# A change to a kernel

A Trainium2 kernel in raw Bass. Each change is traced through the code before it is run; then its result is given, and at the end why.

## The inputs

From the reference program:

~~~python
D_MODEL = 1024
BATCH = 1
SEQ = 128
DEPTH = 2
DEC_BATCH = 1
DEC_SEQ = 256
PAST_LEN = 128
GRID_W = 64
HEAD_DIM = 64
DIFF_HEADS = 4
GQA_HEADS = 8
GQA_KV_HEADS = 2
GQA_GROUP = GQA_HEADS // GQA_KV_HEADS
DIFF_WIDTH = DIFF_HEADS * 2 * HEAD_DIM
GQA_WIDTH = GQA_HEADS * HEAD_DIM
KV_WIDTH = GQA_KV_HEADS * HEAD_DIM
MIX_WIDTH = DIFF_WIDTH + GQA_WIDTH
IN_COLS = 3 * DIFF_WIDTH + GQA_WIDTH + 2 * KV_WIDTH
IN_SPLITS = (DIFF_WIDTH, 2 * DIFF_WIDTH, 3 * DIFF_WIDTH,
             3 * DIFF_WIDTH + GQA_WIDTH, 3 * DIFF_WIDTH + GQA_WIDTH + KV_WIDTH)
D_FF = 2816
N_EXPERTS = 8
TOP_K = 2
N_DENSE = (DEPTH + 1) // 2
N_MOE = DEPTH // 2
Q_BLOCK = 128
ROPE_THETA = 10000.0
EPS = 1e-6
DEEPNORM_ALPHA = (2 * DEPTH) ** 0.25
DEEPNORM_BETA = (8 * DEPTH) ** -0.25
kernel_name = "hybrid_diffusion_diffattn_gqa_moe_step"
~~~

The reference program's inputs, by name, type and shape:

~~~text
x_prompt: float32 [1, 128, 1024]
x_sample: float32 [1, 256, 1024]
cache_a_k: float32 [1, 2, 128, 4, 2, 64]
cache_a_v: float32 [1, 2, 128, 4, 128]
cache_b_k: float32 [1, 2, 128, 2, 64]
cache_b_v: float32 [1, 2, 128, 2, 64]
c: float32 [1, 1024]
c_ctx: float32 [1024]
w_ada: float32 [2, 1024, 6144]
b_ada: float32 [2, 6144]
w_in: float32 [2, 1024, 2304]
w_out: float32 [2, 1024, 1024]
diff_lambda: float32 [2, 4, 64]
diff_subln: float32 [2, 128]
qk_norm_gain: float32 [2, 2, 64]
ln_gain: float32 [2, 2, 1024]
ln_bias: float32 [2, 2, 1024]
w_ffn_gate: float32 [1, 1024, 2816]
w_ffn_up: float32 [1, 1024, 2816]
w_ffn_down: float32 [1, 2816, 1024]
w_router: float32 [1, 1024, 8]
w_moe_gate: float32 [1, 8, 1024, 2816]
w_moe_up: float32 [1, 8, 1024, 2816]
w_moe_down: float32 [1, 8, 2816, 1024]
~~~

## The kernel

This version passes the check below. Parts that the changes do not touch are left out, as marked.

~~~python
import math
from contextlib import ExitStack
import numpy as np
import concourse.bass as bass
from concourse import mybir
F32 = mybir.dt.float32
F32R = mybir.dt.float32r
I32 = mybir.dt.int32
ALU = mybir.AluOpType
ACT = mybir.ActivationFunctionType
AX = mybir.AxisListType.X
P = 128
D = 1024
KD = D // P
# ... lines 15 to 25 left out
NCH = F // FC
# ... lines 27 to 31 left out
TOKENS = NT * P
# ... lines 33 to 42 left out
C_ID, C_UP, C_ONES = 0, 128, 256
# ... lines 44 to 63 left out
LOADS = 4
# ... lines 65 to 67 left out
STEPS = 33
HELD = 4
# ... lines 70 to 77 left out
RESTS = 22
# ... lines 79 to 83 left out
def blocks_of(groups, tail, partner):
# ... lines 85 to 87 left out
    if partner:
        out.append((partner, WIDEST, 2 * groups + (tail > 0), 1))
    return out
def steps_of(blocks, paired):
    out = []
    for n, (at, sc, role) in enumerate(supers_of(paired)):
# ... lines 94 to 99 left out
        out += first + small + halves[0][len(first):] + [q for half in halves[1:] for q in half]
    return out
def is_split(ng):
    return ng in (1, 2)
# ... lines 104 to 176 left out
VARIANTS = SINGLES + [(groups, tail, partner) for groups in (1, 2) for tail in range(3) for partner in (1, 2)]
# ... lines 178 to 216 left out
def build(nc, x_prompt, x_sample, cache_a_k, cache_a_v, cache_b_k, cache_b_v, c, c_ctx, w_ada,
# ... lines 218 to 221 left out
    with ctx:
# ... lines 223 to 228 left out
        def sem(name):
            return ctx.enter_context(nc.semaphore(name))
# ... lines 231 to 252 left out
        hT, hT_parts = sb_two("hT", [P, KD, TOKENS])
# ... lines 254 to 266 left out
        lam_exp = sb("lam_exp", [P, 2])
# ... lines 268 to 335 left out
        hT_hi = o_parts[:, :, :].rearrange("p i d -> p (i d)")[:, 0:2 * D].rearrange("p (k t) -> p k t", k=KD)
# ... lines 337 to 341 left out
        mixed_end = hT[:, :, :].rearrange("p k t -> p (k t)")[:, 0:D]
# ... lines 343 to 345 left out
        before = small[:, 7 * NE * NE:8 * NE * NE].rearrange("p (a e) -> p a e", a=NE)
# ... lines 347 to 353 left out
        y_sb = qkv_flat[:, 4096:4096 + HELD * D].rearrange("p (b d) -> p b d", b=HELD)
        y_ctx, y_cond = y_sb, hT[:, :, :].rearrange("p k t -> p (k t)").rearrange("p (b d) -> p b d", b=3)
# ... lines 356 to 361 left out
        ps = ctx.enter_context(nc.psum_tensor("ps", [P, 8, 512], F32))
        ident = cst[:, C_ID:C_ID + P]
# ... lines 364 to 405 left out
        hidT_mm = sem("hidT_mm")
        hidT_copied = sem("hidT_copied")
        hidT_rest = sem("hidT_rest")
# ... lines 409 to 423 left out
        sched_ready = sem("sched_ready")
        hTok_mm = sem("hTok_mm")
        hTok_copied = sem("hTok_copied")
        slots_ready = sem("slots_ready")
        pick_ready = sem("pick_ready")
        table_cleared = sem("table_cleared")
        rows_scattered = sem("rows_scattered")
        x_stored = sem("x_stored")
        x_back = sem("x_back")
        rows_landed = sem("rows_landed")
        base_turned = sem("base_turned")
# ... lines 435 to 441 stand in the diff
        d_freed = sem("d_freed")
        y_mm = sem("y_mm")
        y_act = sem("y_act")
        y_dve = sem("y_dve")
        folded = sem("folded")
        hT_hi_ready = sem("hT_hi_ready")
        hT_lo_ready = sem("hT_lo_ready")
        sub_hi = sem("sub_hi")
        sub_lo = sem("sub_lo")
        sub_used = sem("sub_used")
        raw_down = sem("raw_down")
# ... lines 453 to 470 left out
        DENSE = NT * NCH
# ... lines 472 to 522 left out
        def parts_at(s):
            return [3] if s == 1 else [4, 5] if s == 2 else [s + 3] if s + 3 < DENSE else []
        def expert_loop(eng, at_top, run):
# ... lines 526 to 530 left out
            ahead = []
            last = len(VARIANTS) - 1
            with nc.body(f"{name}_top", valid_engines=on):
                t = nc.snap(count, min_val=0, max_val=NE - 1)
                variant = eng.value_load(sched[0:1, bass.ds(t + T_KIND, 1)], min_val=0, max_val=last)
                def hint(lo, hi):
                    if lo == hi:
                        ahead.append(eng.mark_branch_hint_location())
# ... lines 539 to 547 left out
                for k in tested[:-1]:
                    eng.br_eq(variant, k, on_true=f"{name}_size{k}", on_false=f"{name}_not{k}").branch_hint(ahead[k])
                    nc.switch_bb(f"{name}_not{k}")
                eng.br(f"{name}_size{tested[-1]}").branch_hint(ahead[tested[-1]])
            for k, (ng, tail, partner) in enumerate(VARIANTS):
                with nc.body(f"{name}_size{k}", valid_engines=on):
                    back = eng.mark_branch_hint_location()
                    top = NE - 2 if partner else NE - 1
                    run(nc.snap(count, min_val=0, max_val=top), ng, tail, partner)
                    nc.regs_alu(count, count, 2 if partner else 1, op=ALU.add)
# ... lines 558 to 563 left out
        def _(sp):
# ... lines 565 to 600 left out
            def freed(t, pos):
# ... lines 602 to 604 left out
                elif pos == GRANULES - 1:
                    sp.wait_ge(y_mm, t * HELD + HELD)
# ... lines 607 to 619 left out
            sp.wait_ge(sched_ready, 1)
# ... lines 621 to 639 left out
        def _(pool):
# ... lines 641 to 713 left out
            pool.wait_ge(rest_turned, NE)
# ... lines 715 to 740 left out
        def _(act):
            def copy_ada_row(l, j):
# ... lines 743 to 752 left out
                act.activation(dst, ps[:, piece_bank(l, j), :], ACT.Copy).then_inc(ada_row_copied, 1)
            def split_proj_weight(l, h):
# ... lines 755 to 765 left out
                act.activation(hi, value, ACT.Copy).then_inc(weight_hi, 1)
            def split_ffn_weight(q):
# ... lines 768 to 778 left out
                act.activation(hi, value, ACT.Copy).then_inc(weight_hi, 1)
# ... lines 780 to 784 left out
            def modulate_tile(l, i):
# ... lines 786 to 789 left out
                for kc in range(KD):
                    src = ps[:, 2 * i + kc // 4, P * (kc % 4):P * (kc % 4) + P]
                    ins = act.activation(hT[:, kc, P * i:P * i + P], src, ACT.Identity, bias=mod[:, 2 * s, kc, cd:cd + 1],
# ... lines 793 to 795 left out
                act.activation(hi[:, :, P * i:P * i + P], hT[:, :, P * i:P * i + P], ACT.Copy).then_inc(input_hi, 1)
            def modulate(l, which):
                h = l
                hi = None if which else proj_in_hi
                for kc in range(KD):
                    if kc % 2:
                        if hi is not None:
                            act.wait_ge(hT_dve, 4 * h + kc // 2 + 1)
                            act.activation(hi[:, kc, :], hT[:, kc, :], ACT.Copy).then_inc(input_hi, 1)
# ... lines 805 to 808 left out
                    act.activation(hT[:, kc, 0:P], ps[:, b, 0:P], ACT.Identity,
                                   bias=mod[:, 2 * which, kc, 0:1], scale=mod[:, 2 * which + 1, kc, 0:1])
                    act.activation(hT[:, kc, P:TOKENS], ps[:, b, P:TOKENS], ACT.Identity,
                                   bias=mod[:, 2 * which, kc, 1:2],
                                   scale=mod[:, 2 * which + 1, kc, 1:2]).then_inc(hT_act, 1)
                    if hi is not None:
                        act.wait_ge(hT_act, 4 * h + kc // 2 + 1)
                        act.activation(hi[:, kc, :], hT[:, kc, :], ACT.Copy).then_inc(input_hi, 1)
            def copy_qkv(l, place):
                n = ORDER[place]
                c0, w = PIECE_COLS[n]
                for i in range(NT):
# ... lines 821 to 826 left out
                    act.activation(dst, src, ACT.Copy).then_inc(qkv_copied, 1)
            def copy_qt(l, gs):
                for g in gs:
# ... lines 830 to 836 left out
                    act.activation(dst, ps[:, 4 + g % 4, 0:P * m].rearrange("p (h t) -> p h t", h=m),
                                   ACT.Copy).then_inc(qt_copied, 1)
# ... lines 839 to 850 left out
            def copy_pT(l, v):
# ... lines 852 to 858 left out
                act.activation(pT[:, v % 2, cc, 0:nk], ps[:, 4 + cc, 0:nk], ACT.Copy).then_inc(pT_act, 1)
            def copy_second_gate(l):
                for k in range(12, 16):
# ... lines 862 to 865 left out
                    act.activation(gate[:, k4 % 2, 512 * (k4 // 2):512 * (k4 // 2) + 512],
                                   ps[:, 6 + k % 2 if l else k4, :], ACT.Copy).then_inc(ada_exp_copied, 1)
            def copy_hiddenT(s, k, w):
                act.wait_ge(hidT_mm, s + 1)
                dst = (hidT_hi if w == FC else hidT)[:, k % 2, :, :].rearrange("p f t -> p (f t)")[:, 0:w]
                act.activation(dst, ps[:, 6 + k % 2, 0:w], ACT.Copy).then_inc(hidT_copied, 1)
            def silu(s, k, w):
                act.wait_ge(gu_mm, s + 1)
                act.activation(sil[:, k % 2, 0:w], ps[:, 6 + k % 2, 0:w], ACT.Silu).then_inc(sil_ready, 1)
            act.wait_ge(cond_loaded, 32)
            act.wait_ge(pads_cleared, 2)
            act.activation(cond[:, :, 0:2], cond_raw[:, :, :].rearrange("p a k -> p k a"), ACT.Silu).then_inc(silu_done, 1)
            for l in range(DEPTH):
# ... lines 879 to 891 left out
                act.activation(lam_exp[:, :], lam_sum[:, :], ACT.Exp).then_inc(lam_exps, 1)
# ... lines 893 to 912 left out
                for i in range(NT):
                    for hf in range(2):
                        act.wait_ge(oT_mm, 6 * l + 2 * i + hf + 1)
                        act.activation(proj_in_hi[:, 4 * hf:4 * hf + 4, P * i:P * i + P],
                                       ps[:, 2 * i + hf, :].rearrange("p (k t) -> p k t", k=4),
                                       ACT.Copy).then_inc(input_hi, 1)
# ... lines 919 to 927 left out
                else:
                    silu(0, 0, FC)
                    split_ffn_weight(2)
                    for s in range(1, DENSE + 1):
# ... lines 932 to 936 left out
                        if s < DENSE:
                            silu(s, s, FC)
                        if s == DENSE - 1:
# ... lines 940 to 945 left out
            for n, k in enumerate(HALF_ORDER):
                act.wait_ge(hTok_mm, n + 1)
                act.activation(h_rows[:, k // 2, 512 * (k % 2):512 * (k % 2) + 512], ps[:, 1 + k, :],
                               ACT.Copy).then_inc(hTok_copied, 1)
# ... lines 950 to 952 left out
            def load_row_block(at, tall, p0, i):
                act.dma_start(x[p0:p0 + tall, i, :], h_table[at, :]).then_inc(rows_landed, 16)
# ... lines 955 to 961 left out
            def base_columns(n):
                act.wait_ge(base_turned, n)
                act.activation(hT[:, 0:4, 0:P], ps[:, 6, :].rearrange("p (k t) -> p k t", k=4), ACT.Copy).then_inc(base_act, 1)
# ... lines 965 to 967 left out
            act.wait_ge(xT_mm, 16).then_inc(rows_landed, 16)
            load_row_block(slice(P, 2 * P), P, 0, 1)
            load_row_block(slice(2 * P, TOKENS), P, 0, 2)
            act.wait_ge(xT_mm, 16).then_inc(rows_landed, 16)
            act.wait_ge(rows_cleared, 16 * -(-ROWS_MAX // P))
            act.wait_ge(sched_ready, 1).then_inc(rows_out, STORES)
            act.wait_ge(sched_ready, 1).then_inc(y_act, HELD)
            def expert(t, ng, tail, partner):
                turns = 2 if partner else 1
                s0 = t * STEPS + DENSE
                blocks = blocks_of(ng, tail, partner)
                steps = steps_of(blocks, partner > 0)
                _, ends = ends_of(steps, blocks)
                def counted_to(k):
                    return 1 if k < len(steps) - 1 else 1 + turns * STEPS - len(steps)
                def silu_step(k):
                    _, _, sc, b, _ = steps[k]
                    rows, f = step_shape(sc, blocks[b][0])
                    act.wait_ge(gu_mm, s0 + (k + 1))
                    act.activation(hid_e[0:rows, k % 2, 0:f], ps[0:rows, 6 + k % 2, 0:f], ACT.Silu).then_inc(
                        sil_ready, counted_to(k))
                def copy_turned(k):
                    _, _, sc, b, _ = steps[k]
                    _, n = step_shape(sc, blocks[b][0])
                    dst = hidT_hi_e if k in in_parts else hidT_e
                    act.wait_ge(hidT_mm, s0 + (k + 1))
                    act.activation(dst[:, k % 2, 0:n], ps[:, 6 + k % 2, 0:n], ACT.Copy).then_inc(
                        hidT_copied, counted_to(k))
                in_parts = split_steps(steps, blocks) if is_split(ng) else []
                subs = subs_of(steps, blocks)[0] if is_split(ng) else []
                seen = set()
                def split_high(i):
                    pos, raw = sub_view(ring, subs[i])
                    if pos not in seen:
                        seen.add(pos)
                        act.wait_ge(ring_landed[pos % GRANULES], t * 32 + 32 * (pos // GRANULES + 1))
                    if i == 0:
                        act.wait_ge(rows_out, t * STORES + STORES)
                    if i >= HI_SLOTS:
                        act.wait_ge(sub_used, t * SUBS + (i - HI_SLOTS + 1))
                    act.activation(hi_slots[i % HI_SLOTS].rearrange("p (q f) -> p q f", q=4), raw, ACT.Copy).then_inc(
                        sub_hi, 1 if i < len(subs) - 1 else 1 + turns * SUBS - len(subs))
                def subs_before(k):
# ... lines 1011 to 1018 stand in the diff
                    if k:
                        copy_turned(k - 1)
                    if k < len(steps):
                        ahead = subs_before(k + 1)
                        early = ahead[:2] if len(ahead) > 2 else []
                        for i in early:
                            split_high(i)
                        silu_step(k)
                        if k == 2 and partner:
                            act.wait_ge(rest_turned, t + 1)
                            act.wait_ge(rows_landed, t * (16 * LOADS) + 16 * LOADS)
                            act.wait_ge(rest_turned, t + 1).then_inc(rows_landed, 16 * LOADS)
                            next_rows(t + turns)
                        elif k == 2:
                            with act.If(t < NE - 1):
                                act.wait_ge(rest_turned, t + 1)
                                act.wait_ge(rows_landed, t * (16 * LOADS) + 16 * LOADS)
# ... lines 1036 to 1051 stand in the diff
                act.wait_ge(rows_out, t * STORES + STORES)
                for n, k in enumerate(sorted(ends)):
                    b = ends[k]
                    kind, _, bank, _ = blocks[b]
                    count = 1 if n < len(blocks) - 1 else turns * HELD - len(blocks) + 1
                    act.wait_ge(y_mm, y0 + (n + 1))
                    if kind == 0:
                        ins = act.activation(y_sb[:, b, 0:512], ps[:, bank, :], ACT.Copy)
                    elif kind == 2:
                        ins = act.activation(y_sb[0:64, b, 0:512], ps[0:64, bank, :], ACT.Copy)
                    else:
                        ins = act.activation(y_sb[0:32, b, 0:256], ps[0:32, bank, 0:256], ACT.Copy)
                    ins.then_inc(y_act, count)
                def store_rows():
                    act.wait_ge(y_act, t * HELD + HELD * (turns + 1))
                    act.wait_ge(y_dve, t * HELD + HELD * (turns + 1))
# ... lines 1068 to 1071 left out
                        act.dma_start(y_rows[bass.ds(row, tall), :], y_sb[0:tall, b, :]).then_inc(rows_out, 16)
                        left -= 16
                    if left:
                        act.wait_ge(y_act, t * HELD + HELD * (turns + 1)).then_inc(rows_out, left)
                if partner:
                    store_rows()
                else:
                    with act.If(t < NE - 1):
                        store_rows()
                    with act.If(t == NE - 1):
                        for b in range(len(blocks)):
                            act.wait_ge(pick_turned, b + 1)
# ... lines 1084 to 1101 stand in the diff
                act.activation(x[:, i, :], ps[:, 2 * i:2 * i + 2, :].rearrange("p a n -> p (a n)"), ACT.Identity,
                               bias=shift[:, i:i + 1], scale=rstd[:, i:i + 1]).then_inc(normed, 1)
        @block.vector
        def _(dve):
            chain = [0]
            n_rstd = [0]
            def link(ins):
                chain[0] += 1
                ins.then_inc(dve_step, 1)
                dve.wait_ge(dve_step, chain[0])
            def rstd_of(width, mean_scale, src, meanwhile=lambda: None):
                dve.tensor_scalar(var_in[:, 0:width], src, mean_scale, EPS, ALU.mult, ALU.add).then_inc(var_ready, 1)
# ... lines 1114 to 1137 left out
            def tile_rest(l, i):
                part = (slice(None), slice(None), slice(P * i, P * i + P))
                input_rest(hT_parts[part], hT[part], (proj_in_hi if l else ffn_in_hi)[part])
            def modulate(l, which):
# ... lines 1142 to 1144 left out
                for kc in range(1, KD, 2):
                    dve.wait_ge(xT_mm, 8 * h + kc + 1)
                    b = 4 + kc % 2
                    dve.tensor_scalar(hT[:, kc, 0:P], ps[:, b, 0:P], mod[:, 2 * which + 1, kc, 0:1],
                                      mod[:, 2 * which, kc, 0:1], ALU.mult, ALU.add)
                    dve.tensor_scalar(hT[:, kc, P:TOKENS], ps[:, b, P:TOKENS], mod[:, 2 * which + 1, kc, 1:2],
                                      mod[:, 2 * which, kc, 1:2], ALU.mult, ALU.add).then_inc(hT_dve, 1)
                    if hi is not None:
                        for q in ([0] if kc == 1 else [kc - 2, kc - 1]):
                            input_rest(hT_parts[:, q, :], hT[:, q, :], hi[:, q, :])
                if hi is not None:
                    input_rest(hT_parts[:, KD - 1, :], hT[:, KD - 1, :], hi[:, KD - 1, :])
# ... lines 1157 to 1194 left out
            def lam(l):
# ... lines 1196 to 1202 left out
                link(dve.tensor_tensor(neg_lam[:, :], lam_exp[:, 1:2], lam_exp[:, 0:1], ALU.subtract))
# ... lines 1204 to 1309 left out
            for l in range(DEPTH):
# ... lines 1311 to 1368 left out
                else:
                    ffn_mul(0, 0, FC)
                    weight_rest(*ffn_part(2))
                    for s in range(1, DENSE + 1):
                        if s:
                            dve.wait_ge(hidT_copied, s)
                            b = (s - 1) % 2
                            dve.tensor_tensor(hidT_lo[:, b, :, :],
                                              ps[:, 6 + b, 0:FC].rearrange("p (f t) -> p f t", f=2),
                                              hidT_hi[:, b, :, :].bitcast(F32), ALU.subtract).then_inc(hidT_rest, 1)
# ... lines 1379 to 1382 left out
                        if s == DENSE - 1:
                            dense_norm([0])
                        if s < DENSE:
# ... lines 1386 to 1415 left out
            def base_columns(n):
                dve.wait_ge(base_turned, n)
                dve.tensor_copy(hT[:, 4:8, 0:P], ps[:, 7, :].rearrange("p (k t) -> p k t", k=4)).then_inc(base_dve, 1)
# ... lines 1419 to 1521 left out
            dve.tensor_copy(sched[:, :], table_f[:, :, :].rearrange("p a n -> p (a n)")).then_inc(sched_ready, 1)
# ... lines 1523 to 1540 left out
            dve.wait_ge(sched_ready, 1).then_inc(y_dve, HELD)
# ... lines 1542 to 1548 left out
            def fold(m):
                i, late = divmod(m, 2)
                dve.wait_ge(x_back, 16)
                dve.wait_ge(early_landed[m], 16)
                dve.scalar_tensor_tensor(out=early_rows, in0=early_rows,
                                         scalar=gate_late[:, i:i + 1] if late else row_gate[:, 0, i:i + 1],
                                         in1=gate[:, min(i, 1), :], op0=ALU.mult, op1=ALU.mult).then_inc(folded, 1)
                dve.wait_ge(folded, 2 * m + 1)
                dve.scalar_tensor_tensor(out=x[:, i, :], in0=x[:, i, :], scalar=1.0 if late else ALPHA, in1=early_rows,
                                         op0=ALU.mult, op1=ALU.add).then_inc(folded, 1)
            def picks_by_token(blocks):
                dve.wait_ge(hidT_copied, DENSE + NE * STEPS)
# ... lines 1561 to 1568 left out
            def gated_rows(blocks):
                dve.wait_ge(y_act, HELD * (NE + 1))
                dve.wait_ge(y_dve, HELD * (NE + 1))
# ... lines 1572 to 1576 left out
            def expert(t, ng, tail, partner):
                turns = 2 if partner else 1
                s0 = t * STEPS + DENSE
                blocks = blocks_of(ng, tail, partner)
                steps = steps_of(blocks, partner > 0)
                _, ends = ends_of(steps, blocks)
                in_parts = split_steps(steps, blocks) if is_split(ng) else []
                subs = subs_of(steps, blocks)[0] if is_split(ng) else []
                raw_gate_up, raw_downs, _ = raw_steps(steps, blocks)
                waited = set()
                def split_low(i):
                    _, raw = sub_view(ring, subs[i])
                    low = part_view(ring_parts, subs[i])
                    kind, _, n, _, _, _, _ = subs[i]
                    if (kind, n) not in waited:
                        waited.add((kind, n))
                        if kind == "gu" and n in raw_gate_up:
                            dve.wait_ge(gu_mm, s0 + (raw_gate_up[n] + 1))
                        if kind == "d" and n in raw_downs:
                            dve.wait_ge(raw_down, t * RAWS + (raw_downs[n] + 1))
                    dve.wait_ge(sub_hi, t * SUBS + (i + 1))
                    dve.tensor_tensor(low, raw, hi_slots[i % HI_SLOTS].rearrange("p (q f) -> p q f", q=4).bitcast(F32),
                                      ALU.subtract).then_inc(
                                          sub_lo, 1 if i < len(subs) - 1 else 1 + turns * SUBS - len(subs))
                def subs_before(k):
                    return [i for i, sub in enumerate(subs) if sub[1] == k]
                def turned_rest(k):
                    n = step_shape(steps[k][2], 0)[1]
                    dve.wait_ge(hidT_copied, s0 + (k + 1))
                    dve.tensor_tensor(hidT_lo_e[k % 2][:, 0:n], ps[:, 6 + k % 2, 0:n],
                                      hidT_hi_e[:, k % 2, 0:n].bitcast(F32), ALU.subtract).then_inc(
                                          hidT_rest, 1 if k != in_parts[-1] else 1 + turns * RESTS - len(in_parts))
                if subs:
                    dve.wait_ge(hT_hi_ready, t + 1)
                    dve.wait_ge(gu_mm, s0 + 1)
                    dve.tensor_tensor(hT_parts[:, :, 0:P * ng], hT[:, :, 0:P * ng], hT_hi[:, :, 0:P * ng].bitcast(F32),
                                      ALU.subtract).then_inc(hT_lo_ready, turns)
                    for i in subs_before(1):
                        split_low(i)
                else:
                    dve.wait_ge(sched_ready, 1).then_inc(sub_lo, turns * SUBS)
                    dve.wait_ge(sched_ready, 1).then_inc(hidT_rest, turns * RESTS)
                    dve.wait_ge(sched_ready, 1).then_inc(hT_lo_ready, turns)
                for k, (_, _, sc, b, _) in enumerate(steps):
                    rows, f = step_shape(sc, blocks[b][0])
                    if k == 0 and ng:
                        continue
                    if k - 1 in in_parts:
                        turned_rest(k - 1)
                    ahead = subs_before(k + 1)
                    early = ahead[:2] if len(ahead) > 2 else []
                    for i in early:
                        split_low(i)
                    dve.wait_ge(sil_ready, s0 + (k + 1))
# ... lines 1631 to 1643 stand in the diff
                if partner:
                    dve.wait_ge(base_turned, t + 2).then_inc(base_dve, 1)
                    base_columns(t + turns + 1)
                else:
                    with dve.If(t < NE - 1):
                        base_columns(t + turns + 1)
                if partner:
                    dve.wait_ge(rest_turned, t + 2).then_inc(rest_dve, 1)
                if ng == 0:
                    dve.wait_ge(rest_turned, t + 1).then_inc(rest_dve, 1)
                y0 = t * HELD + HELD * (turns - 1)
                dve.wait_ge(rows_out, t * STORES + STORES)
                for n, k in enumerate(sorted(ends)):
                    b = ends[k]
                    kind, _, bank, _ = blocks[b]
                    count = 1 if n < len(blocks) - 1 else turns * HELD - len(blocks) + 1
                    dve.wait_ge(y_mm, y0 + (n + 1))
                    if kind == 0:
                        ins = dve.tensor_copy(y_sb[:, b, 512:1024], ps[:, bank + 1, :])
                    elif kind == 2:
                        ins = dve.tensor_copy(y_sb[0:64, b, 512:1024], ps[64:128, bank, :])
                    else:
                        for c in range(1, 4):
                            ins = dve.tensor_copy(y_sb[0:32, b, 256 * c:256 * c + 256],
                                                  ps[32 * c:32 * c + 32, bank, 0:256])
                    ins.then_inc(y_dve, count)
                if not partner:
                    with dve.If(t == NE - 1):
                        gated_rows(blocks)
# ... lines 1673 to 1681 stand in the diff
            expert_loop(dve, first_product, expert)
            def variance(n):
                i = LAST_ORDER[n]
                dve.wait_ge(token_mm, n + 1)
                for a in range(2):
                    ins = dve.bn_stats(stats[:, a, :], ps[:, 2 * i + a, :])
                link(ins)
                link(dve.bn_aggr(mv_end[:, i, :], stats[:, :, :]))
                dve.tensor_scalar(var_in[:, i:i + 1], mv_end[:, i, 1:2], 1.0, EPS, ALU.mult, ALU.add).then_inc(var_ready, 1)
            def shift_of(i):
                n_rstd[0] += 1
# ... lines 1693 to 1709 left out
        def _(pe):
            def ada_rows(l, j, k, chunks=range(KD)):
                a = 12 * l + j
                if chunks[0] == 0:
# ... lines 1714 to 1716 left out
                    elif l and j < 4:
                        pe.wait_ge(hidT_rest, DENSE)
# ... lines 1719 to 1729 left out
            def ada_expand(l, k):
# ... lines 1731 to 1736 left out
                else:
                    half, cd = k % 4 // 2, k % 2
                    if k < 8:
                        pe.wait_ge(ada_row_copied, 12 * l + 4 + half + 1)
                        row = ada_row[:, :]
                    else:
                        pe.wait_ge(ada_row_copied, 12 * l + 12)
                        row = gate2_rows[:, half, :]
# ... lines 1745 to 1749 left out
            def turn_x_tile(l, i):
# ... lines 1751 to 1753 left out
                for kc in range(KD):
                    ins = pe.transpose(ps[:, 2 * i + kc // 4, P * (kc % 4):P * (kc % 4) + P], x[:, i, P * kc:P * kc + P], ident)
                ins.then_inc(x_turned, 1)
            def turn_x(l, which):
# ... lines 1758 to 1761 left out
                for kc in range(KD):
                    if kc >= 2:
                        pe.wait_ge(hT_dve if kc % 2 else hT_act, 4 * h + kc // 2)
                    for i in range(NT):
                        ins = pe.transpose(ps[:, 4 + kc % 2, P * i:P * i + P], x[:, i, P * kc:P * kc + P], ident)
# ... lines 1767 to 1775 left out
            def logits(kc):
                for i in range(NT):
                    ins = pe.matmul(ps[:, i, 0:NE], hT[:, kc, P * i:P * i + P], w_rt[:, kc, :],
# ... lines 1779 to 1803 left out
            def project(l, n):
# ... lines 1805 to 1810 left out
                for half in range(2):
                    project_half(l, 2 * n + half, [(3 * n + i) % 4 for i in range(NT)],
                                 bank_free if half == 0 else lambda i: None, qkv_mm)
            def turn_qk(l, gs):
                for g in gs:
# ... lines 1816 to 1822 left out
                    for m in range(1 if n in (4, "cb") else 4):
# ... lines 1824 to 1827 left out
                        ins = pe.transpose(ps[:, 4 + g % 4, P * m:P * m + P], src, ident)
# ... lines 1829 to 1839 left out
            def turn_p(l, v):
# ... lines 1841 to 1846 left out
                for cc in range(1 if pr < 4 else 2):
                    for kb in range(1 if i == 0 else 3):
                        ins = pe.transpose(ps[:, 4 + cc, P * kb:P * kb + P],
                                           prob[:, v % 2, cc, P * kb:P * kb + P], ident)
# ... lines 1851 to 1872 left out
            def gate_up(s, half):
                ch, i = divmod(s, NT)
                _, lo, hi = ffn_part(3 * ch + half)
# ... lines 1876 to 1878 left out
                for q in range(4):
                    kc = 4 * half + q
                    ins = split_products(ps[:, 6 + s % 2, :], ffn_in_hi[:, kc, t], hT_parts[:, kc, t], hi[:, q, :],
                                         lo[:, q, :], kc == 0, kc == KD - 1)
                if half:
                    ins.then_inc(gu_mm, 1)
            def turn_hidden(s, k):
                pe.wait_ge(hid_ready, s + 1)
                for f in range(2):
                    ins = pe.transpose(ps[:, 6 + k % 2, P * f:P * f + P], hid[:, k % 2, P * f:P * f + P], ident)
                ins.then_inc(hidT_mm, 1)
            def down(s):
                ch, i = divmod(s, NT)
                lo, hi = [w.rearrange("p (f n) -> p f n", f=2) for w in ffn_part(3 * ch + 2)[1:]]
                pe.wait_ge(hidT_rest, s + 1)
# ... lines 1894 to 1901 left out
            for l in range(DEPTH):
# ... lines 1903 to 1938 left out
                for i in range(NT):
                    for hf in range(2):
                        for m in range(4):
                            ins = pe.transpose(ps[:, 2 * i + hf, P * m:P * m + P],
                                               o[:, i, P * (4 * hf + m):P * (4 * hf + m) + P], ident)
# ... lines 1944 to 1963 left out
                if l == 0:
                    for s in range(DENSE + 1):
                        ch, i = divmod(s, NT)
                        if s < DENSE:
                            if i == 0:
                                pe.wait_ge(weight_lo, PROJ_HALVES + 3 * ch + 2)
                            if s >= 2:
                                pe.wait_ge(hidT_rest, s - 1)
# ... lines 1972 to 1982 left out
                        if s < DENSE:
                            gate_up(s, 1)
                        if s == DENSE - 1:
                            pe.wait_ge(bada_loaded, 32)
                            ada_rows(1, 0, first_gu[1])
                        if s == DENSE:
# ... lines 1989 to 2008 left out
            def turn_back(k):
                i, hf = divmod(k, 2)
                for m in range(4):
                    ins = pe.transpose(ps[:, 1 + k, P * m:P * m + P], hT[:, 4 * hf + m, P * i:P * i + P], ident)
# ... lines 2013 to 2018 left out
                    pe.matmul(ps[:, 0, 32 + NE * i:32 + NE * i + NE], cst[:, C_ONES:C_ONES + P], chosen[:, b, :],
                              start=(b == 0), stop=False)
                pe.matmul(ps[:, 0, 32 + NE * i:32 + NE * i + NE], cst[:, C_UP:C_UP + P], chosen[:, i, :],
                          start=(i == 0), stop=True)
            for i in range(NT):
                ins = pe.matmul(ps[:, 0, 64:64 + NE], cst[:, C_ONES:C_ONES + P], chosen[:, i, :],
                                start=(i == 0), stop=(i == NT - 1))
            ins.then_inc(prefix_mm, 1)
            for k in HALF_ORDER[3:]:
                turn_back(k)
            def turn_rows(i, banks):
# ... lines 2030 to 2035 stand in the diff
                for i in range(NT):
                    ins = pe.matmul(ps[:, 6 + kc // 4, P * (kc % 4):P * (kc % 4) + P], h_rows[:, i, P * kc:P * kc + P],
                                    first_pick[:, i, :], start=(i == 0), stop=(i == NT - 1))
            ins.then_inc(base_turned, 1)
            pe.wait_ge(sched_ready, 1)
            def expert(t, ng, tail, partner):
                turns = 2 if partner else 1
                s0 = t * STEPS + DENSE
                blocks = blocks_of(ng, tail, partner)
                steps = steps_of(blocks, partner > 0)
                starts, ends = ends_of(steps, blocks)
                seen = set()
                in_parts = split_steps(steps, blocks) if is_split(ng) else []
                subs, sub_at = subs_of(steps, blocks) if is_split(ng) else ([], {})
# ... lines 2050 to 2058 left out
                def last_in_parts(k):
                    return blocks[steps[k][3]][1] == P * (ng - 1)
                def gate_up_in_parts(k, half):
# ... lines 2062 to 2065 left out
                    for kc in range(4 * half, 4 * half + 4):
# ... lines 2067 to 2070 left out
                        t_hi, t_lo = hT_hi[:, kc, col:col + P], hT_parts[:, kc, col:col + P]
# ... lines 2072 to 2078 left out
                    if half:
                        ins.then_inc(gu_mm, counted_to(k))
                def down_in_parts(k):
                    n_super, _, sc, b, h = steps[k]
                    bank = blocks[b][2]
                    pe.wait_ge(hidT_rest, DENSE + t * RESTS + (in_parts.index(k) + 1))
# ... lines 2085 to 2103 left out
                    if sc == NSUPER - 1 and partner and last_in_parts(k):
                        ins.then_inc(y_mm, HELD)
                    elif k == max(ends):
                        ins.then_inc(y_mm, HELD)
# ... lines 2108 to 2117 left out
                def counted_to(k):
                    return 1 if k < len(steps) - 1 else 1 + turns * STEPS - len(steps)
                def gate_up_of(k, half):
# ... lines 2121 to 2125 left out
                    frees_first = k == 1 and half == 0 and ends_super(0)
                    bank = 6 + k % 2
                    for kc in range(4 * half, 4 * half + 4):
# ... lines 2129 to 2133 left out
                        if kind == 0:
                            ins = pe.matmul(ps[:, bank, :].rearrange("p (a f) -> p a f", a=2), hT[:, kc, col:col + P],
                                            wt[:, :, FC * h:FC * h + FC], start=st, stop=sp_)
                        elif kind == 2:
                            f = w // 2
                            for j in range(2):
                                ins = pe.matmul(ps[64 * j:64 * j + 64, bank, 0:2 * f].rearrange("p (a f) -> p a f", a=2),
                                                hT[:, kc, col:col + 64], wt[:, :, f * j:f * j + f],
                                                start=st, stop=sp_)
                                first = first or ins
                        else:
                            for j in range(w // P):
                                ins = pe.matmul(ps[32 * j:32 * j + 32, bank, 0:FC].rearrange("p (a f) -> p a f", a=2),
                                                hT[:, kc, col:col + 32], wt[:, :, P * j:P * j + P],
# ... lines 2148 to 2153 left out
                    if half:
                        ins.then_inc(gu_mm, counted_to(k))
                def turn_of(k):
                    _, _, sc, b, _ = steps[k]
                    _, f = step_shape(sc, blocks[b][0])
                    pe.wait_ge(hid_ready, s0 + (k + 1))
                    for q in range(f // P):
                        ins = pe.transpose(ps[:, 6 + k % 2, P * q:P * q + P], hid_e[:, k % 2, P * q:P * q + P], ident)
                    ins.then_inc(hidT_mm, counted_to(k))
                def down_of(k):
# ... lines 2164 to 2166 left out
                    pe.wait_ge(hidT_copied, s0 + (k + 1))
# ... lines 2168 to 2190 left out
                                                wt[:, 256 * n:256 * n + 256], start=st, stop=sp_)
                                if frees and f == fs[0] and n == 0:
                                    ins.then_inc(gu_freed, 1)
                        if r == 1 and sc < NSUPER - 1 and ends_granule(k, f // 2):
                            ins.then_inc(d_freed, 1)
                    if sc == NSUPER - 1 and n_super < len(supers_of(partner > 0)) - 1 and ends_granule(k, 0):
                        ins.then_inc(y_mm, HELD)
                    if in_parts and n_super in raw_downs and blocks[b][3] == 0 and (k or ng > 1):
                        done = raw_downs[n_super] if k else 0
                        ins.then_inc(raw_down, 1 if done < n_raw - 1 else 1 + turns * RAWS - n_raw)
                    if partner and k == max(ends):
# ... lines 2202 to 2210 stand in the diff
                    pe.wait_ge(base_dve, t + 1).then_inc(rest_turned, 1)
                if not in_parts:
                    pe.wait_ge(sched_ready, 1).then_inc(sub_used, turns * SUBS)
                if not in_parts or n_raw == 0:
                    pe.wait_ge(sched_ready, 1).then_inc(raw_down, turns * RAWS)
# ... lines 2216 to 2222 stand in the diff
                    if k == 0:
                        seen.update(gu_granule(0, 0, kc)[0] for kc in range(KD))
                        continue
                    if k in in_parts:
                        gate_up_in_parts(k, 0)
                    elif k < len(steps):
                        gate_up_of(k, 0)
                    if k:
                        turn_of(k - 1)
                    if k in in_parts:
                        gate_up_in_parts(k, 1)
                    elif k < len(steps):
                        gate_up_of(k, 1)
                    if k:
                        if k == 1:
# ... lines 2238 to 2253 stand in the diff
                            down_of(k - 1)
                if not partner:
                    with pe.If(t == NE - 1):
                        rows_of_tokens(blocks)
            def rows_of_tokens(blocks):
                for b in range(len(blocks)):
                    pe.wait_ge(pick_by_token, b + 1)
                    if b == 2:
                        pe.wait_ge(pick_by_slot, 1)
                    for i in range(NT):
                        ins = pe.transpose(ps[:, 6 + b % 2, P * i:P * i + P], by_token[:, P * i:P * i + P], ident)
                    ins.then_inc(pick_turned, 1)
                pe.wait_ge(y_act, HELD * (NE + 1))
                pe.wait_ge(y_dve, HELD * (NE + 1))
                for tiles in ((1, 2), (0,)):
                    for i in tiles:
                        for a in range(2):
                            pe.matmul(ps[:, 2 * i + a, :], ident, x[:, i, 512 * a:512 * a + 512], start=True, stop=False)
# ... lines 2272 to 2282 left out
            def first_step_small(t, kind):
                for kc in range(KD):
                    pos, r = gu_granule(0, 0, kc)
                    if r == 0:
                        pe.wait_ge(ring_landed[pos], t * 32 + 32)
                    wt = half_view(ring, pos, r).rearrange("p (a f) -> p a f", a=2)
                    tall = tail_tokens(kind)
                    f = FS * tall // P
                    for j in range(P // tall):
                        ins = pe.matmul(ps[tall * j:tall * j + tall, 6, 0:2 * f].rearrange("p (a f) -> p a f", a=2),
                                        hT[:, kc, 0:tall], wt[:, :, f * j:f * j + f], start=(kc == 0), stop=(kc == KD - 1))
                    if r == 1 and kc < KD - 1:
                        ins.then_inc(gu_freed, 1)
# ... lines 2296 to 2309 stand in the diff
                        wt = half_view(ring, pos, r).rearrange("p (a f) -> p a f", a=2)
                        ins = pe.matmul(ps[:, 6, :].rearrange("p (a f) -> p a f", a=2), hT[:, kc, 0:P], wt[:, :, 0:FC],
                                        start=(kc == 0), stop=(kc == KD - 1))
                    ins.then_inc(gu_mm, 1)
                with pe.If(variant < 1):
                    pe.wait_ge(base_act, t + 1)
                    pe.wait_ge(base_dve, t + 1)
                    first_step_small(t, 1)
                with pe.If(variant == 1):
                    pe.wait_ge(base_act, t + 1)
                    pe.wait_ge(base_dve, t + 1)
                    first_step_small(t, 2)
# ... lines 2322 to 2344 left out
~~~

## The check

Each version is built for the chip and then run in the instruction-level simulator with its race detector on. The run must end, and the outputs must be finite and agree with the reference within bounds. A version can fail by a data race, a semaphore race, a deadlock, NaN or inf, wrong values, a read of memory that it has not written, or a refusal by the build. The simulator fills memory that was never written with NaN and refuses most reads of bytes that still belong to an earlier tile.

## Change 1, to the kernel above

~~~diff
--- before.py
+++ after.py
@@ -435,7 +435,6 @@
         base_act = sem("base_act")
         base_dve = sem("base_dve")
         rest_turned = sem("rest_turned")
-        rest_act = sem("rest_act")
         rest_dve = sem("rest_dve")
         ring_landed = [sem(f"ring_landed{k}") for k in range(GRANULES)]
         gu_freed = sem("gu_freed")
@@ -1011,8 +1010,6 @@
                     return [i for i, sub in enumerate(subs) if sub[1] == k]
                 if not subs:
                     act.wait_ge(sched_ready, 1).then_inc(sub_hi, turns * SUBS)
-                if turns > (ng > 0):
-                    act.wait_ge(sched_ready, 1).then_inc(hT_hi_ready, turns - (ng > 0))
                 for i in subs_before(1):
                     split_high(i)
                 for k in range(1 if ng else 0, len(steps) + 1):
@@ -1036,16 +1033,14 @@
                                 next_rows(t + turns)
                         for i in ahead[len(early):]:
                             split_high(i)
+                if turns > (ng > 0):
+                    act.wait_ge(hidT_mm, s0 + turns * STEPS).then_inc(hT_hi_ready, turns - (ng > 0))
                 if partner:
                     act.wait_ge(base_turned, t + 2).then_inc(base_act, 1)
                     base_columns(t + turns + 1)
                 else:
                     with act.If(t < NE - 1):
                         base_columns(t + turns + 1)
-                if partner:
-                    act.wait_ge(rest_turned, t + 2).then_inc(rest_act, 1)
-                if ng == 0:
-                    act.wait_ge(rest_turned, t + 1).then_inc(rest_act, 1)
                 rows = [act.value_load(sched[0:1, bass.ds(t + (T_ROW + role), 1)], min_val=0, max_val=ROWS_MAX)
                         for role in range(turns)]
                 y0 = t * HELD + HELD * (turns - 1)
@@ -1084,18 +1079,14 @@
                             act.activation(by_slot[:, b, :], ps[:, 6 + b % 2, 0:NT * P], ACT.Copy).then_inc(pick_by_slot, 1)
             def first_silu(t, variant):
                 with act.If(variant > 1):
-                    act.wait_ge(rest_turned, t + 1)
-                    for q in range(2):
-                        ins = act.activation(hT[:, 0:4, P + P * q:2 * P + P * q],
-                                             ps[:, 2 * q, :].rearrange("p (k t) -> p k t", k=4), ACT.Copy)
-                    ins.then_inc(rest_act, 1)
                     act.wait_ge(base_act, t + 1)
                     act.wait_ge(base_dve, t + 1)
-                    act.wait_ge(rest_act, t + 1)
-                    act.wait_ge(rest_dve, t + 1)
-                    act.activation(hT_hi, hT[:, :, 0:2 * P], ACT.Copy).then_inc(hT_hi_ready, 1)
+                    act.activation(hT_hi[:, :, 0:P], hT[:, :, 0:P], ACT.Copy)
                     act.wait_ge(gu_mm, t * STEPS + (DENSE + 1))
                     act.activation(hid_e[:, 0, 0:FC], ps[:, 6, 0:FC], ACT.Silu).then_inc(sil_ready, 1)
+                    act.wait_ge(rest_dve, t + 1)
+                    act.activation(hT_hi[:, :, P:2 * P], hT[:, :, P:2 * P], ACT.Copy).then_inc(hT_hi_ready, 1)
+            act.activation(lam_exp[:, 0:1], lam_exp[:, 0:1], ACT.Silu)
             expert_loop(act, first_silu, expert)
             for n, i in enumerate(LAST_ORDER):
                 act.wait_ge(shift_ready, n + 1)
@@ -1631,13 +1622,16 @@
                     dve.tensor_tensor(hid_e[0:rows, k % 2, 0:f], hid_e[0:rows, k % 2, 0:f],
                                       ps[0:rows, 6 + k % 2, f:2 * f], ALU.mult).then_inc(
                                           hid_ready, 1 if k < len(steps) - 1 else 1 + turns * STEPS - len(steps))
-                    for i in ahead[len(early):]:
+                    late = ahead[len(early):]
+                    for i in late[:1]:
+                        split_low(i)
+                    if k == len(steps) - 1 and k in in_parts:
+                        turned_rest(k)
+                    for i in late[1:]:
                         split_low(i)
                     if (ng > 0) <= k < 2 * NT + (ng > 0) and not partner:
                         with dve.If(t == NE - 1):
                             fold(k - (ng > 0))
-                if len(steps) - 1 in in_parts:
-                    turned_rest(len(steps) - 1)
                 if not partner:
                     with dve.If(t == NE - 1):
                         picks_by_token(blocks)
@@ -1673,9 +1667,10 @@
             def first_product(t, variant):
                 with dve.If(variant > 1):
                     dve.wait_ge(rest_turned, t + 1)
-                    for q in range(2):
-                        ins = dve.tensor_copy(hT[:, 4:8, P + P * q:2 * P + P * q],
-                                              ps[:, 2 * q + 1, :].rearrange("p (k t) -> p k t", k=4))
+                    for q in range(4):
+                        c = P + P * (q // 2)
+                        ins = dve.tensor_copy(hT[:, 4 * (q % 2):4 * (q % 2) + 4, c:c + P],
+                                              ps[:, q, :].rearrange("p (k t) -> p k t", k=4))
                     ins.then_inc(rest_dve, 1)
                     dve.wait_ge(sil_ready, t * STEPS + (DENSE + 1))
                     dve.tensor_tensor(hid_e[:, 0, 0:FC], hid_e[:, 0, 0:FC], ps[:, 6, FC:2 * FC], ALU.mult).then_inc(hid_ready, 1)
@@ -2030,6 +2025,11 @@
                 for kc in range(KD):
                     ins = pe.transpose(ps[:, banks[kc // 4], P * (kc % 4):P * (kc % 4) + P], x[:, i, P * kc:P * kc + P], ident)
                 return ins
+            def turn_half_rows(i, half):
+                for q in range(4):
+                    kc = 4 * half + q
+                    ins = pe.transpose(ps[:, 6 + half, P * q:P * q + P], x[:, i, P * kc:P * kc + P], ident)
+                return ins
             pe.wait_ge(hTok_copied, 6)
             pe.wait_ge(pick_ready, 1)
             for kc in range(KD):
@@ -2202,9 +2202,16 @@
                         ins.then_inc(y_mm, HELD)
                     elif k in ends and not partner and not in_parts:
                         ins.then_inc(y_mm, 1 if k < max(ends) else HELD - len(blocks) + 1)
+                def hidden_copied():
+                    pe.wait_ge(hidT_copied, s0 + turns * STEPS)
+                    if len(steps) - 1 in in_parts:
+                        pe.wait_ge(hidT_rest, DENSE + (t + turns) * RESTS)
                 def turn_next(n):
                     pe.wait_ge(rows_landed, (n + 1) * (16 * LOADS))
-                    turn_rows(0, (6, 7)).then_inc(base_turned, 1)
+                    spare = len(steps) % 2
+                    turn_half_rows(0, spare)
+                    hidden_copied()
+                    turn_half_rows(0, 1 - spare).then_inc(base_turned, 1)
                 if ng == 0:
                     pe.wait_ge(base_act, t + 1)
                     pe.wait_ge(base_dve, t + 1)
@@ -2216,7 +2223,6 @@
                 for k in range(len(steps) + 1):
                     if k == 1:
                         if ng:
-                            pe.wait_ge(rest_act, t + 1)
                             pe.wait_ge(rest_dve, t + 1)
                     if in_parts and k == in_parts[0]:
                         pe.wait_ge(hT_lo_ready, t + 1)
@@ -2238,16 +2244,14 @@
                             pe.wait_ge(y_act, t * HELD + HELD)
                             pe.wait_ge(y_dve, t * HELD + HELD)
                         if k == len(steps):
-                            pe.wait_ge(hidT_copied, s0 + turns * STEPS)
-                            if k - 1 in in_parts:
-                                pe.wait_ge(hidT_rest, DENSE + (t + turns) * RESTS)
                             if partner:
-                                pe.wait_ge(hidT_copied, s0 + turns * STEPS).then_inc(base_turned, 1)
-                                pe.wait_ge(hidT_copied, s0 + turns * STEPS).then_inc(rest_turned, 1)
+                                pe.wait_ge(sched_ready, 1).then_inc(base_turned, 1)
+                                pe.wait_ge(sched_ready, 1).then_inc(rest_turned, 1)
                                 turn_next(t + turns)
                             else:
                                 with pe.If(t < NE - 1):
                                     turn_next(t + turns)
+                                hidden_copied()
                         if k - 1 in in_parts:
                             down_in_parts(k - 1)
                         else:
@@ -2296,14 +2300,15 @@
                 ins.then_inc(gu_mm, 1)
             def first_step(t, variant):
                 with pe.If(variant > 1):
-                    pe.wait_ge(y_act, t * HELD + HELD)
-                    pe.wait_ge(y_dve, t * HELD + HELD)
-                    pe.wait_ge(rows_landed, t * (16 * LOADS) + 16 * LOADS)
-                    turn_rows(1, (0, 1))
-                    turn_rows(2, (2, 3)).then_inc(rest_turned, 1)
                     pe.wait_ge(base_act, t + 1)
                     pe.wait_ge(base_dve, t + 1)
                     for kc in range(KD):
+                        if kc == KD // 2:
+                            pe.wait_ge(y_act, t * HELD + HELD)
+                            pe.wait_ge(y_dve, t * HELD + HELD)
+                            pe.wait_ge(rows_landed, t * (16 * LOADS) + 16 * LOADS)
+                            turn_rows(1, (0, 1))
+                            turn_rows(2, (2, 3)).then_inc(rest_turned, 1)
                         pos, r = gu_granule(0, 0, kc)
                         if r == 0:
                             pe.wait_ge(ring_landed[pos], t * 32 + 32)
~~~

### Trace

1. Hunks in order.
   - `rest_act` is deleted.
   - Act: the `hT_hi_ready` filler moves from before the step loop to after it, now behind `hidT_mm`. The two `rest_act` fillers go.
   - `first_silu`: Act no longer copies banks 0 and 2 into `hT`. `hT_hi` is written in two halves around the Silu. A one-column Silu on `lam_exp` is added before the loop.
   - DVE `expert`: the last `turned_rest` moves between `late[:1]` and `late[1:]`.
   - `first_product`: DVE evacuates banks 0 to 3.
   - PE: `turn_half_rows` and `hidden_copied` are added. `turn_next` fills one of banks 6 and 7 early. The `rest_act` wait goes. The partner fillers wait only on `sched_ready`.
   - `first_step`: the tile 1 and 2 transposes move between kc 3 and kc 4.

2. `rest_act`. Its printed increments (two fillers, `first_silu`) and waits (`first_silu`, PE at `k == 1`) all go. Left-out lines cannot be inspected for the name. The act-side copies covered `hT[:, 0:4, P:3P]`. In the new DVE loop q=0 takes bank 0 to kc 0-3, columns 128-255; q=1 bank 1 to kc 4-7, same columns; q=2 and q=3 take banks 2 and 3 to columns 256-383. `turn_rows(1, (0, 1))` and `turn_rows(2, (2, 3))` write exactly that layout, so nothing is left stale.

3. `rest_dve` counts. With ng>0, `first_product` gives 1 and a partner adds 1 after `rest_turned, t + 2`; with ng=0 the filler gives 1. The total is `turns` each time. PE waits `rest_dve, t + 1` at k=1 before reading those columns or writing downs into banks 0-3. DVE is now the only reader of those banks, so that one wait covers all of them.

4. Do the early bank 6 matmuls in `first_step` meet another engine? PE waits `base_act, t + 1` and `base_dve, t + 1` first, so both base reads of banks 6 and 7 are complete. The previous expert's y copies may still run, but printed gate/up and turning work uses 6 and 7 while y sits in block banks, `2 * groups + (tail > 0)` for a partner block, at most 5 for groups 1 or 2. Banks 0-3 are touched only after `y_act` and `y_dve` at `t * HELD + HELD`. The accumulation in bank 6 has `start` at kc=0; the transposes between kc 3 and kc 4 go to other banks. By the Trainium skill's PSUM page a `first_mm` clears bits only in its own bank, so the sum survives.

5. Can `first_step` and its peers wait in a ring? PE finishes kc 0-3, waits for y counts issued by the previous expert and for `rows_landed`, loaded at its k=2, then raises `rest_turned`. DVE copies and raises `rest_dve`, then waits for `sil_ready`. PE ends kc 4-7 and raises `gu_mm`; Act does Silu and only then waits `rest_dve, t + 1`. Each wait points at something already issued. No ring.

6. `hT_hi[:, :, 0:P]` is written sooner, without `rest_turned`. Who may still read the old contents? PE's `gate_up_in_parts` of the previous expert, and DVE's subtraction. `base_act, t + 1` follows `base_turned`, raised on PE transposes after every gate/up of that expert; matmuls complete in program order. DVE's read precedes `hT_lo_ready`, awaited by PE before the first split step. Its source columns 0:P are ordered by both base waits.
   For t=0, `base_turned` 1 comes after all earlier printed PE work; other users of `o_parts` in left-out lines cannot be checked.

7. The second half, `hT_hi[:, :, P:2 * P]`, waits `rest_dve, t + 1`, so its input is written. Its completion raises `hT_hi_ready`, and Act's strict FIFO puts the first half before it. The next overwrite of those `hT` columns by `first_product` waits for `rest_turned`, itself behind `y_act` of the expert that read them; this also covers an expert that is not split.

8. The `hT_hi_ready` filler. `hidT_mm` reaches `s0 + turns * STEPS`, because `counted_to` gives (len-1) + 1 + turns*33 - len = turns*33. For a partner: t+1 from the copy, t+2 from the filler. For ng=0: the filler gives t+1. Only Act increments it, and DVE's `t + 1` wait in a partner expert needs only the copy. PE depends on nothing from the filler in that expert, so it cannot stall `hidT_mm`.

9. `turn_next`, with an even length such as 22: `spare` = 0, so `turn_half_rows(0, 0)` writes bank 6 early. The last step 21 used bank 7; step 20 used bank 6. With length 21, `spare` = 1, bank 7, and the last step 20 used bank 6. Is the spare bank drained? At PE iteration len-1, `down_of(len-2)` waits `hidT_copied, s0 + (k + 1)`, or `down_in_parts` waits `hidT_rest` for that step, so Act's copy and DVE's subtraction are finished. The other half follows `hidden_copied()`. Rows kc 0-3 land in 6 and 4-7 in 7, as `base_columns` reads them. The last transpose carries `base_turned`, after the first half in order.

10. For t = 7 the `If` is false, and `hidden_copied()` after it still guards the last down. For a partner, `turn_next` contains the call. Neither arm loses the wait.

11. Partner fillers on `sched_ready` fire earlier. Could they satisfy an older wait? Before k=len PE has passed `rest_dve, t + 1` and the base waits, so level t+1 of both semaphores was already reached by real transposes. The filler makes t+2; the real base makes t+3. Act and DVE `base_columns(t + 3)` still need the transpose. All increments come from PE, in order.

12. The moved `turned_rest`. DVE now blocks on `hidT_copied` before `late[1:]`. Act issues all its `split_high` for that step before `copy_turned(len-1)`. Could one need `sub_used` that depends on a blocked `split_low`? It needs sub i-HI_SLOTS. A sub consumed by the last down cannot be the one, since that down already needed the same `copy_turned`, which follows `split_high` on Act. An earlier sub has its low part issued in an earlier step or as `early`/`late[0]`. PE's `turn_of(len-1)` needs `hid_ready`, already raised. `subs_of` and the SP's ring releases are left out, so a ring release tied to a late low part is not visible. The printed lines give no cycle.
   The `hidT_lo_e` buffer's previous reader, the down of step len-3 or of an earlier step, precedes `turn_of(len-1)` on PE.

13. The `lam_exp` Silu reads bytes written by `ACT.Exp`. DVE's reads of them precede its `sched_ready`, which Act has awaited. The column is finite input, in its own buffer, and legal for ScalarE.

14. Weighing. No ordering was found missing. The riskiest new access is the early transpose into bank `6 + spare`, closed by `pe.wait_ge(hidT_copied, s0 + (k + 1))` or the `hidT_rest` wait of the step before last. Second is the DVE reorder, with some hidden lines behind it. The forecast is that the version will pass.

Verdict before the run: it passes the check (chance of passing: 84 in 100).

### Result

The version passed the check. It also gave the right result on a Trainium2 chip.

## Why change 1 passed

A near version failed with a semaphore race:

~~~text
SemaphoreRace: DVE (I-54472) waits for semaphore $218 hT_hi_ready >= 2, which can be met by Activation (I-2278) (incremented it to 2) and also by Activation (I-7334) (incremented it to 3): on hardware the wait may pass after either.
~~~

From that version to this one:

~~~diff
--- before.py
+++ after.py
@@ -1011,6 +1011,4 @@
                 if not subs:
                     act.wait_ge(sched_ready, 1).then_inc(sub_hi, turns * SUBS)
-                if turns > (ng > 0):
-                    act.wait_ge(sched_ready, 1).then_inc(hT_hi_ready, turns - (ng > 0))
                 for i in subs_before(1):
                     split_high(i)
@@ -1036,4 +1034,6 @@
                         for i in ahead[len(early):]:
                             split_high(i)
+                if turns > (ng > 0):
+                    act.wait_ge(hidT_mm, s0 + turns * STEPS).then_inc(hT_hi_ready, turns - (ng > 0))
                 if partner:
                     act.wait_ge(base_turned, t + 2).then_inc(base_act, 1)
~~~

The place most easily broken is the `hT_hi_ready` filler. For a partner expert the copy raises the semaphore to t+1 and the filler to t+2, while DVE's `dve.wait_ge(hT_hi_ready, t + 1)` may still be pending.

In the kernel before the change, the copy stood before the Silu. DVE waited for `sil_ready` in `first_product`, so the copy's increment had already come when DVE reached that wait. The change moves the increment behind the Silu, and that protection is gone.

The near version kept the filler at the start of `expert`, behind only `sched_ready`. DVE's wait for 2 could then be met by the increment to 2 or by the one to 3: likely t = 1 with a partner, the copy and then the filler.

The new `act.wait_ge(hidT_mm, s0 + turns * STEPS)` closes this. That count needs the last `turn_of`, which needs DVE's last `hid_ready`, issued after its `hT_hi_ready` wait. The rule is the message's: a wait must not be met by different, unordered increments. On a chip the near version could also do harm (not run): the PSUM page warns that a sequencer instruction's increment can fire before earlier engine work completes.

The trace in hindsight. The forecast was right, but the risk shown by the near version was not closed. Step 8 recounted the filler and `turns*33` correctly and asked only whether it could stall PE. It never asked whether the filler could meet DVE's pending `t + 1` wait, though it cited the `hidT_mm` wait that prevents this. Step 11 put that very question to `base_turned` and `rest_turned`. Step 14 ranked the early transpose first.

Steps 2, 6 and 12 rested partly on left-out lines: other uses of `rest_act`, earlier users of `o_parts`, and `subs_of` with the ring releases. The pass settles those doubts for the simulator on the paths that ran, and the correct chip run agrees.

To carry over. When an increment moves behind the signal that used to order a consumer after it, check whether any filler on the same semaphore can now meet the consumer's wait, and find the wait that places the filler after that consumer's wait or after the increments which that wait counts.
